# A change to a kernel

A Trainium2 kernel in Tile. Each change is traced through the code before it is run; then its result is given, and at the end why.

## The inputs

From the reference program:

~~~python
D_MODEL = 1024
BATCH = 1
SEQ = 512
DEPTH = 2
N_META = 16
N_MIXERS = 2
EXPAND = 2
D_INNER = EXPAND * D_MODEL
RMS_EPS = 1e-6
N_RWKV_LAYERS = (DEPTH + 1) // 2
N_MLA_LAYERS = DEPTH // 2
RWKV_HEAD = 64
RWKV_HEADS = D_INNER // RWKV_HEAD
DECAY_LORA = 64
AAA_LORA = 64
RWKV_WIDTHS = (D_INNER, D_INNER, D_INNER, D_INNER, DECAY_LORA, AAA_LORA)
N_LERP = len(RWKV_WIDTHS)
RWKV_IN = sum(RWKV_WIDTHS)
GN_EPS = 64e-5
MLA_HEADS = 16
QK_NOPE = 128
QK_ROPE = 64
V_HEAD = 128
Q_LORA = 512
KV_LORA = 256
MLA_IN = Q_LORA + KV_LORA + QK_ROPE + D_INNER
ROPE_THETA = 10000.0
Q_BLOCK = 128
kernel_name = "hybrid_rwkv7_mla_meta_sandwich"
_drawn_inputs = setup_inputs
def setup_inputs(seed: int = 0) -> dict:
    key = jax.random.key(seed)
    ks = jax.random.split(key, 24)
    f32 = jnp.float32
    nrm = lambda k, shape, s: jax.random.normal(k, shape, f32) * s
    NR, NM = N_RWKV_LAYERS, N_MLA_LAYERS
    return {
        "x": nrm(ks[0], (BATCH, SEQ, D_MODEL), 1.0),
        "meta_tokens": nrm(ks[1], (N_META, D_MODEL), 1.0),
        "norm_pre": 1.0 + nrm(ks[2], (DEPTH, D_MODEL), 0.02),
        "norm_post": 1.0 + nrm(ks[3], (DEPTH, D_MODEL), 0.02),
        "rwkv_mu": jax.random.uniform(ks[4], (NR, N_LERP, D_MODEL), f32),
        "rwkv_w_in": nrm(ks[5], (NR, D_MODEL, RWKV_IN), D_MODEL ** -0.5),
        "rwkv_w0": -2.0 + nrm(ks[6], (NR, D_INNER), 0.5),
        "rwkv_w2": nrm(ks[7], (NR, DECAY_LORA, D_INNER), 0.5 * DECAY_LORA ** -0.5),
        "rwkv_a0": nrm(ks[8], (NR, D_INNER), 0.1),
        "rwkv_a2": nrm(ks[9], (NR, AAA_LORA, D_INNER), 0.5 * AAA_LORA ** -0.5),
        "rwkv_k_k": 0.85 + nrm(ks[10], (NR, D_INNER), 0.05),
        "rwkv_k_a": 1.0 + nrm(ks[11], (NR, D_INNER), 0.05),
        "rwkv_r_k": nrm(ks[12], (NR, D_INNER), 0.1),
        "rwkv_ln_w": 1.0 + nrm(ks[13], (NR, D_INNER), 0.02),
        "rwkv_ln_b": nrm(ks[14], (NR, D_INNER), 0.02),
        "rwkv_w_out": nrm(ks[15], (NR, D_INNER, D_MODEL), D_INNER ** -0.5),
        "mla_w_in": nrm(ks[16], (NM, D_MODEL, MLA_IN), D_MODEL ** -0.5),
        "mla_q_norm": 1.0 + nrm(ks[17], (NM, Q_LORA), 0.02),
        "mla_w_q_up": nrm(ks[18], (NM, Q_LORA, MLA_HEADS * (QK_NOPE + QK_ROPE)), Q_LORA ** -0.5),
        "mla_kv_norm": 1.0 + nrm(ks[19], (NM, KV_LORA), 0.02),
        "mla_w_kv_up": nrm(ks[20], (NM, KV_LORA, MLA_HEADS * (QK_NOPE + V_HEAD)), KV_LORA ** -0.5),
        "mla_w_out": nrm(ks[21], (NM, D_INNER, D_MODEL), D_INNER ** -0.5),
    }
def setup_inputs(seed=0):
    import zlib
    import numpy as np
    out = dict(_drawn_inputs(seed))
    spreads = {}
    factors = {'rwkv_k_k': 3.247,
     'rwkv_ln_w': 2.969,
     'mla_q_norm': 5.321,
     'mla_kv_norm': 3.479,
     'rwkv_ln_b': 3.634}
    for name, (base, spread) in spreads.items():
        noise = np.random.default_rng([zlib.crc32(name.encode()), seed]).standard_normal(out[name].shape)
        drawn = base * np.exp(spread * noise) if base else spread * noise
        out[name] = __import__('jax').numpy.asarray(drawn.astype(out[name].dtype))
    for name, factor in factors.items():
        out[name] = (out[name] * factor).astype(out[name].dtype)
    return out
~~~

## The kernel

This version passes the check below. Parts that the changes do not touch are left out, as marked.

~~~python
from contextlib import ExitStack
import concourse.bass as bass
import concourse.tile as tile
from concourse import mybir
F32 = mybir.dt.float32
F32R = mybir.dt.float32r
F16 = mybir.dt.float16
AF = mybir.ActivationFunctionType
ALU = mybir.AluOpType
PSUM = bass.MemoryType.PSUM
D = 1024
DI = 2048
T = 528
NM = 16
KT = 8
NP = 16
HT = 264
RMS_EPS = 1e-6
GN_EPS = 64e-5
KAPPA = 0.6065306597126334
class Par:
# ... lines 22 to 24 left out
    def add(cls, name, w):
# ... lines 26 to 37 left out
        self.pool, self.bufs, self.rings = pool, bufs, {}
    def tile(self, shape, dt, name, tag=None):
        t = self.pool.tile(list(shape), dt, name=name, tag=tag or name)
        ring = self.rings.setdefault(tag or name, [])
        if len(ring) >= self.bufs:
            Places.prior[t.tensor.name] = ring[-self.bufs]
        ring.append(t.tensor.name)
        return t
class K:
    def __init__(self, ctx, tc, a):
        self.ctx, self.tc, self.nc, self.a = ctx, tc, tc.nc, a
        self.uid = 0
    def nm(self, s):
        self.uid += 1
        return f"{s}_{self.uid}"
    def pool(self, name, bufs, space=None, ctx=None):
        kw = {} if space is None else {"space": space}
        return Places((ctx or self.ctx).enter_context(self.tc.tile_pool(name=name, bufs=bufs, **kw)), bufs)
    def consts(self):
        nc = self.nc
        cp = self.cp = self.pool("consts", 1)
        self.par = cp.tile([128, Par.n], F32, name="par")
        self.ones, self.ident, self.center = (cp.tile([128, 128], F32, name=n) for n in ("ones", "ident", "center"))
        self.bones = cp.tile([128, 128], F32R, name="bones")
        self.omka = cp.tile([128, NP], F32, name="omka")
        nc.gpsimd.memset(self.ones, 1.0)
        for name, x in (("eps_gn", GN_EPS), ("one", 1.0), ("eps_rms", RMS_EPS)):
            t = cp.tile([128, 1], F32, name=name)
            setattr(self, name, t)
            nc.gpsimd.memset(t, x)
    def load(self, nc):
        nc.sync.dma_start(self.par, self.a["par"])
        yield
        nc.sync.dma_start(self.ident, self.a["cst"][:, 0:128])
# ... lines 72 to 75 left out
        nc.vector.tensor_scalar(self.omka, self.par[:, o : o + w], -1.0, 1.0, ALU.mult, ALU.add)
        nc.vector.tensor_copy(self.bones, self.center)
        nc.vector.scalar_tensor_tensor(self.center, self.center, -1.0 / 64, self.ident, ALU.mult, ALU.add)
# ... lines 79 to 82 left out
    def split(self, hi, lo, x):
# ... lines 84 to 89 left out
        self.flow, self.name = flow, name
# ... lines 91 to 94 left out
class Flow:
    TICK, BUSY = 10.24 / 3, 3060
    SLACK = 0.0
    AHEAD, SPARE = 0.25, 0.35
# ... lines 99 to 105 left out
        self.ring, self.before, self.closed, self.read = {}, {}, {}, {}
# ... lines 107 to 110 left out
        self.waiting, self.done = [], False
        self.cut = {}
# ... lines 113 to 142 left out
    def takers(self):
        while True:
# ... lines 145 to 147 left out
            yield from self.waiting.pop(0)
    def keys(self, x):
        name = x.tensor.name
        cut = self.cut.get(name)
# ... lines 152 to 160 left out
    def until(self, *keys):
        return lambda: all(k in self.events for k in keys)
    @staticmethod
    def cost(eng, method, out, ins, point):
# ... lines 165 to 167 left out
        if eng == "tensor":
# ... lines 169 to 172 left out
            r = w.shape[0] / 128
            if method == "transpose":
                return [(n / 1.2e3, m / 1.2e3, 2 * n * r)]
# ... lines 176 to 182 stand in the diff
        small = all(x.dtype == F16 for x in [out, *ins])
        if eng == "vector":
            fast = method in ("tensor_copy", "tensor_scalar") and ins[0].space != PSUM or small and method == "tensor_tensor"
            return 0.07 + 0.055 * point + n * (0.52e-3 if fast else 1.06e-3)
        if eng == "scalar":
            return (0.05 if ins[0].space == PSUM else 0.095) + 0.08 * point + n * 0.83e-3
        if eng == "gpsimd":
# ... lines 190 to 195 left out
    def lag(self, before, eng):
        return 0.0 if before == eng else 2.4 if before == "sync" else self.LAGS.get((before, eng), 0.06)
# ... lines 198 to 225 left out
    def issue(self, step, i, t):
        op = step.pop(i)
        eng = getattr(self.real, op.eng)
        for method, args, kw in op.calls:
            getattr(eng, method)(*args, **kw)
        if op.eng == "tensor":
            for run, fill, cols in op.cost:
# ... lines 233 to 240 left out
                part = 1.0 if i == j else (j * self.TICK - self.fill) / run
# ... lines 242 to 262 left out
    def hungry(self, t):
# ... lines 264 to 266 left out
        spare = (i + 1) * self.TICK - t - need / rate
        return need > 0 and -0.2 < spare < self.SPARE
    def run(self, stages):
        stages = [[g, None, None] for g in stages]
        while True:
# ... lines 272 to 307 left out
            _, i, j = best
# ... lines 309 to 311 left out
class Op:
    def __init__(self, eng, call, cost, outs, ins, reads, banks):
        self.eng, self.calls, self.cost, self.outs, self.ins, self.reads, self.banks = eng, [call], cost, outs, ins, reads, banks
        self.events, self.closes = [], []
        self.wide = eng == "tensor" and cost[0][2] >= 256
def bc(m, n):
    return m.unsqueeze(1).to_broadcast([m.shape[0], n, m.shape[1]])
def chunks(t):
    return t[:, NM:T].rearrange("p (c t) -> p c t", t=64), t[:, 0:NM]
H0, H1 = slice(0, 64), slice(64, 128)
class Layer0:
    def __init__(self, g, cx, flow, feed):
        self.g, self.feed = g, feed
        self.nc = self.flow = flow
        for n, m in (("v", NP), ("c", NP), ("a", NP), ("yr", NP)):
            setattr(g, "d_" + n, [g.dp((128, T), n) for _ in range(m)])
# ... lines 328 to 334 stand in the diff
        self.mI, self.mS = m[:, 0, :], m[:, 1, :]
        self.mL = [m[:, 2 + i, :] for i in range(6)]
        self.mQ, self.id16 = m[:, 8, :], m[:, 9, :]
    def tl(self, bufs, shape, tag, dt=F32):
        return self.l[bufs].tile(list(shape), dt, name=self.g.nm(tag), tag=tag)
    def psum(self, tag, cols, bufs):
        return self.flow.psum(self.g.banks[tag], (128, cols), self.g.nm(tag), tag, bufs)
    def one(self):
        return self.psum("pw", 512, 4)
# ... lines 344 to 352 stand in the diff
        out = [(q, v, slice(b, e)) for (q, v), (b, e) in zip(self.two(), HALVES)]
        for part in (hi, lo):
            for q, v, ts in out:
                nc.tensor.matmul(v, self.g.bones, part[:, ts], start=part is hi, stop=part is lo)
        return out
    def tables(self):
        nc = self.nc
        yield self.flow.until("x")
        yield from self.g.load(nc)
# ... lines 362 to 364 left out
            yield
            nc.vector.tensor_copy(self.masks[:, 5 * i : 5 * i + 5], raw.rearrange("p (m t) -> p m t", t=64))
            yield
# ... lines 368 to 377 stand in the diff
            xs.append(wide[2 * k + 1][:, 0:T])
            nc.sync.dma_start(xs[k], a["xt"][k])
            nc.vector.memset(self.u[k][:, 0:1], 0.0)
            if k == KT - 1:
                nc.event("x")
# ... lines 383 to 389 stand in the diff
                nc.scalar.activation(part[k], xs[k], AF.Square)
            else:
                sq = tl(1, (128, T), ("c", "a")[k % 2])
                nc.scalar.activation(sq, xs[k], AF.Square)
                yield
                (nc.gpsimd if k in (3, 5) else nc.vector).tensor_tensor(part[k % 2], part[k % 2], sq, ALU.add)
            yield
        out = self.two()
        for i in range(2):
            for (q, v), (b, e) in zip(out, HALVES):
                nc.tensor.matmul(v, g.ones, part[i][:, b:e], start=(i == 0), stop=(i == 1))
            yield
        rstd = tl(1, (128, T), "ysq")
        for (q, v), (b, e) in zip(out, HALVES):
            nc.scalar.activation(rstd[:, b:e], v, AF.Ln, bias=g.eps_rms, scale=1.0 / D)
# ... lines 405 to 408 left out
        for k in range(KT):
# ... lines 410 to 412 left out
            nc.gpsimd.tensor_tensor(self.dx[k], u[:, :T], u[:, 1:], ALU.subtract)
            nc.event(("u", k))
            yield
        self.places += [self.spare, tl(1, (128, T), "ysq", F32R)]
        nc.event("u")
        yield
# ... lines 419 to 431 stand in the diff
        pools = {4: g.xkp, 5: g.xrp, 1: g.xkp, 0: g.xrp}
        yield self.flow.until("norm")
        for c in (2, 4, 5, 3, 1, 0):
            if c in late:
                yield self.flow.until(late[c])
            for k in range(lane, KT, 2):
                yield self.flow.until("u" if k == KT - 1 else ("u", k))
                xc = tl(1, (128, T), ("sq", "inv")[lane])
                nc.vector.scalar_tensor_tensor(xc, self.dx[k], g.p(f"mu{c}", k), self.u[k][:, 1:], ALU.mult, ALU.add)
                yield
                if c == 3:
                    h, l = tl(2, (128, T), "k", F32R), tl(2, (128, T), "r", F32R)
                    nc.scalar.activation(h, xc, AF.Copy)
                    nc.vector.tensor_tensor(l, xc, h, ALU.subtract)
# ... lines 446 to 460 left out
    def order(self):
        o = [("v", j) for j in range(NP)]
        i, j, n = ORDER
        s = o[:i] + [("lora", 4)] + o[i:j] + [("lora", 5)] + o[j:n]
# ... lines 465 to 467 left out
        return s + [("g", j) for j in range(NP)]
    def units(self):
        base = {"v": 32, "k": 16, "r": 0, "g": 48, "lora": 60}
# ... lines 471 to 477 stand in the diff
        yield from self.multiply(o[:3], ("pg", "pw", "pw"))
        for n, x in enumerate(o[3:]):
            kind, j = x
            early = kind == "lora" or n % 2 and (kind == "v" or kind == "g" and ("within", NP - 1, 1) in flow.events and (j < 10 or ("finish", NP - 1) in flow.events))
            yield from self.multiply([x], ("pw" if early else "pg",))
# ... lines 483 to 486 left out
    def multiply(self, group, where):
        g, nc, flow = self.g, self.nc, self.flow
# ... lines 489 to 492 left out
        for i in range(2):
            for kk in range(4):
                k = 4 * i + kk
                for (kind, j), out in zip(group, outs):
# ... lines 497 to 499 left out
                    whi, wlo = (t[:, kk * 128 : kk * 128 + 128] for t in self.feed.W[((kind, j), i)])
                    for h, (b, e) in enumerate(HALVES):
# ... lines 502 to 510 left out
    def evacuate(self, dst, out, f=AF.Copy, **kw):
        nc = self.nc
        for (q, v), (b, e) in zip(out, HALVES):
# ... lines 514 to 520 stand in the diff
        yield
    def out_k(self, p, out):
        if p >= 2:
            yield self.flow.until(("prepare", p - 2))
# ... lines 525 to 532 left out
    def out_lora(self, c, out):
        nc, tl = self.nc, self.tl
        full = tl(1, (128, T), "P")
        self.evacuate(full, out, AF.Tanh if c == 4 else AF.Copy)
        yield
        hi = tl(2, (128, T), "o", F32R)
# ... lines 539 to 545 left out
        g, nc, tl, flow = self.g, self.nc, self.tl, self.flow
# ... lines 547 to 599 left out
    def out_g(self, p, out):
        g, nc, tl = self.g, self.nc, self.tl
        if p < 8:
            x, s = (g.xrp.tile([128, T], F32, name=g.nm("gx"), tag=f"x{z}{p}") for z in "hl")
        else:
            x = tl(1, (128, T), ("sq", "inv")[p % 2])
# ... lines 606 to 614 stand in the diff
        yield
        nc.scalar.activation(s, s, AF.Exp, scale=-1.0)
        (nc.gpsimd if p < 8 else nc.vector).tensor_tensor(s, s, x, ALU.mult)
# ... lines 618 to 620 left out
    def gate(self):
        g, nc, tl = self.g, self.nc, self.tl
        ys = []
        yield self.flow.until(("prepare", NP - 1))
        for p in range(NP):
# ... lines 626 to 631 left out
            _, s = self.later.pop(0)
# ... lines 633 to 652 left out
    def place_y(self, p):
        g = self.g
        pool, k = (g.xrp, p) if p < 8 else (g.xkp, p - 8)
        g.Y[p] = [pool.tile([128, T], F32R, name=g.nm("y"), tag=f"x{z}{k}") for z in "hl"]
# ... lines 657 to 665 left out
    def prepare(self):
        g, nc, tl = self.g, self.nc, self.tl
        yield self.flow.until(("lerps", 0), ("lerps", 1), "decays2")
        for p in range(NP):
# ... lines 670 to 674 left out
            if p >= 2:
                yield self.flow.until(("sides", p - 2))
            yield self.flow.until(("v", p))
            vx = tl(2, (128, T), "vx")
            nc.sync.dma_start(vx, g.d_v[p])
            yield self.flow.until(("project", p))
            s = self.st[p]
            k, r = s["k"], s["r"]
# ... lines 683 to 689 stand in the diff
                nc.last(q)
            yield
            nc.scalar.activation(inv, inv, AF.Ln)
            nc.scalar.activation(inv, inv, AF.Exp, scale=-0.5)
            yield
            P = tl(1, (128, 9, 65), "P")
            nc.gpsimd.memset(P[:, :, 0:1], 1.0)
            cm, c0 = chunks(c)
            nc.scalar.activation(P[:, 1:9, 1:65], cm, AF.Exp, scale=-KAPPA)
            nc.scalar.activation(P[:, 0, 1 : NM + 1], c0, AF.Exp, scale=-KAPPA)
# ... lines 700 to 706 stand in the diff
            tmp = tl(1, (128, T), "sq")
            nc.gpsimd.tensor_scalar(tmp, at, g.p("k_a", p), g.omka[:, p : p + 1], ALU.mult, ALU.add)
            yield
# ... lines 710 to 713 left out
            kk = inv
            nc.vector.scalar_tensor_tensor(kk, k, g.p("k_k", p), inv, ALU.mult, ALU.mult)
            if p >= 1:
                yield self.flow.until(("sides", p - 1), ("products", p - 1))
            if p == 2:
                yield self.flow.until(("v", NP - 1))
# ... lines 720 to 729 stand in the diff
                    nc.vector.tensor_tensor(KB[hs, 1:9, z, :], xm[hs], ym[hs], ALU.mult)
# ... lines 731 to 749 stand in the diff
            nc.event(("prepare", p))
            yield
    def within(self):
        for p in range(NP):
# ... lines 754 to 761 stand in the diff
    def sides(self):
        for p in range(NP):
            yield self.flow.until(("prepared", p))
            if p == 1:
                yield self.flow.until(("v", NP - 1))
            if p >= 2:
                yield self.flow.until(("recur", p - 2))
            yield from self.side(p)
# ... lines 770 to 778 left out
        self.Lb = self.tl(1, (128, 9, 128), "Lb", F16)
# ... lines 780 to 789 left out
    def invert(self, lane):
        flow = self.flow
        if lane == 0:
            yield from self.blocks()
            for n in ("Tm", "Mh", "Q"):
                setattr(self, n, self.tl(1, (128, 9, 64), n, F16))
            for t in (self.Tm, self.Mh, self.Q):
                flow.cut[t.tensor.name] = CUT * 64
            for t in (self.Mb, self.Qb, self.Lb, *self.X):
                flow.cut[t.tensor.name] = CUT * 128
            flow.cut[self.Xs.tensor.name] = CUT * 32
            flow.events.add("blocks")
        yield flow.until("blocks")
        for p in range(NP):
            yield flow.until(("products", p))
            yield from self.inverse(p, lane)
    def products(self, p):
        g, nc, tl = self.g, self.nc, self.tl
# ... lines 808 to 818 stand in the diff
            qs = [self.one() for _ in range(2)]
# ... lines 820 to 826 stand in the diff
                    nc.vector.tensor_tensor(dst, src, bc(m, 4), ALU.mult)
                    if n == 2:
                        nc.last(qs[i])
                    yield
        gm = []
# ... lines 832 to 848 stand in the diff
        KB, vx = s["KB"], s["vx"]
        SV = s["SV"] = tl(2, (128, 9, 2, 64), "SV")
        KBt = s["KBt"] = tl(2, (128, 9, 128), "KBt")
        nc.gpsimd.memset(SV[H0, 0, 0, :], 0.0)
        nc.gpsimd.memset(SV[H1, 0, 1, :], 0.0)
        def swap(out, t0):
            for hs, other in ((H0, H1), (H1, H0)):
                nc.tensor.matmul(out[other], vx[hs, t0 : t0 + 64], g.center[hs, hs], start=True, stop=True)
        q = self.one()
        swap(q[:, 0:64], 0)
        nc.tensor.transpose(q[:, 128:256], KB[:, 0].rearrange("p s t -> p (s t)"), g.ident)
        nc.scalar.activation(SV[H0, 0, 1, :], q[H0, 0:64], AF.Copy)
        nc.scalar.activation(SV[H1, 0, 0, :], q[H1, 0:64], AF.Copy)
        nc.scalar.activation(KBt[:, 0, :], q[:, 128:256], AF.Copy)
# ... lines 863 to 865 left out
        qv = q.rearrange("p (c t) -> p c t", t=64)
# ... lines 867 to 875 left out
        for c in (0, 4):
            q = self.one()
            qv = q.rearrange("p (c t) -> p c t", t=128)
            for i in range(4):
                nc.tensor.transpose(qv[:, i, :], KB[:, c + i + 1].rearrange("p s t -> p (s t)"), g.ident)
            yield
            nc.scalar.activation(KBt[:, c + 1 : c + 5, :], qv, AF.Copy)
            nc.last(q)
            yield
        nc.event(("sides", p))
        yield
    def inverse(self, p, lane):
        nc = self.nc
        c0, c1 = ((0, CUT), (CUT, 9))[lane]
# ... lines 890 to 899 stand in the diff
            nc.vector.tensor_tensor(Qb[hs, :, hs], Mb[hs, :, hs], bc(self.mQ[hs], nn), ALU.mult)
        yield
        def product(rhs, *lhs, n=64):
            q = self.one()
            qv = q[:, 0 : nn * n].rearrange("p (c t) -> p c t", t=n)
            for ci in range(nn):
                for i, l in enumerate(lhs):
                    nc.tensor.matmul(qv[:, ci, :], l[:, ci, :], rhs(ci), start=(i == 0), stop=(i == len(lhs) - 1))
            return q, qv
        def half(v, b, i):
            return v.rearrange("p (c o b) -> p c o b", o=2, b=b)[:, :, i, :]
        flat = lambda t: t.rearrange("p c t -> p (c t)")
        I = self.id16
        q, v = product(lambda ci: I, Mb)
# ... lines 914 to 942 left out
        q, v = product(lambda ci: Tm[:, ci, :], Mb, Lb)
        yield
        for hs in (H0, H1):
            nc.scalar.activation(Tb[hs, :, hs], Tm[hs], AF.Copy)
        for hs in (H0, H1):
            nc.vector.tensor_tensor(Eb[hs, :, hs], bc(self.id16[hs], nn), v[hs], ALU.subtract)
        nc.last(q)
        yield
        q, v = product(lambda ci: I, Tb)
        nc.scalar.activation(Q, v, AF.Copy)
# ... lines 953 to 982 stand in the diff
                for hs, h in heads:
# ... lines 984 to 1009 stand in the diff
    def recur(self):
        nc, tl = self.nc, self.tl
        for p in range(NP):
            yield self.flow.until(("chunk", p, 0))
            Y = self.st[p]["Y"]
            small = lambda: self.psum("pc", 512, 1)
            for cs in ((1, 2, 3, 4), (5, 6, 7)):
                yp = self.psum("py", 512, 1)
                for i, ci in enumerate(cs):
                    if ci == CUT:
                        yield self.flow.until(("within", p, 1))
                    def taken(y):
# ... lines 1022 to 1030 stand in the diff
            if ci == 0:
                yield flow.until(("within", p, 0), ("sides", p), ("v", NP - 1))
                if p >= 2:
                    yield flow.until(("finish", p - 2))
                self.st[p]["Y"] = tl(2, (128, T), "Y")
            else:
# ... lines 1037 to 1049 stand in the diff
            yield self.flow.until(("prepare", p))
            yield self.flow.until(("recur", p))
            Y = self.st[p]["Y"]
            sq = tl(1, (128, T), "ysq")
# ... lines 1054 to 1060 stand in the diff
                    nc.sync.dma_start(bv, g.d_b[p])
                nc.scalar.activation(rs[:, ts], v, AF.Ln, bias=g.eps_gn, scale=1.0 / 64)
                nc.last(q)
# ... lines 1064 to 1066 left out
            nc.vector.scalar_tensor_tensor(Y, Y, g.p("ln_w", p), rs, ALU.mult, ALU.mult)
            yield
            nc.vector.scalar_tensor_tensor(Y, Y, g.p("ln_b", p), bv, ALU.add, ALU.add)
            nc.sync.dma_start(g.d_yr[p], Y)
# ... lines 1071 to 1081 left out
AHEAD = 36
ORDER = (5, 6, 14)
CUT = 4
EXP_LN = "natural_log_exp_and_others"
EXP_TANH = "exp_and_others"
class Feed:
    def __init__(self, g, flow, ctx):
        self.g, self.nc, self.flow = g, flow, flow
        self.units, self.raw, self.W = ([], []), {}, {}
        self.held, self.next, self.spare = {}, [0, 0], {}
# ... lines 1092 to 1094 left out
    def add(self, key, src, slots, base=0):
# ... lines 1096 to 1100 left out
        self.held[n] = key
    def load(self, z):
        nc, flow, units = self.nc, self.flow, self.units[z]
        if z:
            yield flow.until("heads")
        held, n = {}, 0
        yield flow.until("x")
        for u, src, _, _ in units:
# ... lines 1109 to 1111 left out
                raw = lambda: self.rawp[z].tile([128, 512], F32, name=self.g.nm("wraw"), tag="wraw")
# ... lines 1113 to 1122 left out
    def third(self, keys, *place):
        for u in keys[2::3]:
            self.spare[u] = place
    def split(self, z):
        nc, flow = self.nc, self.flow
        for u, _, n, before in self.units[z]:
# ... lines 1129 to 1134 left out
            hi, lo = (self.pools[n].tile([128, 512], F32R, name=self.g.nm("w"), tag=f"w{z}{n}")[:, 0 : raw.shape[1]] for z in "hl")
# ... lines 1136 to 1141 left out
class Layer1:
    def __init__(self, g, ctx, flow, feed):
        self.g, self.ctx, self.feed = g, ctx, feed
# ... lines 1145 to 1151 left out
    def switch(self, cx):
        g, nc, flow = self.g, self.nc, self.flow
        yield flow.until("gemm0", "gated", "finished")
        cx.close()
        cp = g.pool("cc", 1)
# ... lines 1157 to 1174 left out
        self.m, self.u, self.sums = {}, {}, {}
# ... lines 1176 to 1184 left out
        self.feed.rawp[1] = g.pool("graw", WRAW)
# ... lines 1186 to 1206 left out
    def units(self):
        a, add = self.g.a, self.feed.add
# ... lines 1209 to 1217 left out
        place = lambda: self.tp.tile([128, 512], F32, name=self.g.nm("wraw"), tag="wraw")
        self.feed.third([u[0] for u in self.feed.units[0] if u[0][0][0] in "oi"][12:], place, "layer1")
# ... lines 1220 to 1242 left out
        nc, flow = self.nc, self.flow
# ... lines 1244 to 1263 left out
    def gemm(self):
        g, nc, flow = self.g, self.nc, self.flow
        Y = g.Y
# ... lines 1267 to 1275 left out
        g.wide = ExitStack()
# ... lines 1277 to 1320 left out
        O = self.O
# ... lines 1322 to 1335 left out
    def out_o(self, j, out):
# ... lines 1337 to 1345 left out
        else:
            sq = self.tp.tile([128, T], F32, name=self.g.nm("sq"), tag=f"sq{j % 2}")
# ... lines 1348 to 1351 left out
    def out_half(self, j, h, out):
# ... lines 1353 to 1357 left out
        sq = self.tp.tile([128, HT], F32, name=self.g.nm("sqh"), tag=f"sqh{j}{h}")
        nc.scalar.activation(sq, v, AF.Square)
        self.sums[j, h] = sq
# ... lines 1361 to 1369 left out
    def chain(self, h):
        g, nc, flow = self.g, self.nc, self.flow
# ... lines 1372 to 1384 left out
        for j in range(KT):
# ... lines 1386 to 1389 left out
            sq = self.tp.tile([128, HT], F32, name=g.nm("sqn"), tag=f"sqn{h}{j % 2}")
# ... lines 1391 to 1399 left out
        for j in range(KT):
# ... lines 1401 to 1405 left out
            hi, lo = (t[:, b:e] for t in self.u[j])
# ... lines 1407 to 1414 left out
    def latent_kv(self):
        g, nc, flow = self.g, self.nc, self.flow
        yield flow.until("latents")
        raw, sq = [self.sg(8 + j) for j in range(2)], [self.sg(2 + j) for j in range(2)]
# ... lines 1419 to 1437 left out
        for j in range(2):
            x = raw[j]
            nc.vector.scalar_tensor_tensor(x, x, g.p("kv_norm", j), rs, ALU.mult, ALU.mult)
            hi, lo = self.ckv[j] = self.xr(4 + j)
# ... lines 1442 to 1450 left out
    def rope_k(self):
        g, nc, flow = self.g, self.nc, self.flow
# ... lines 1453 to 1466 left out
        hi, lo = self.krope = self.xr(6)
# ... lines 1468 to 1471 left out
    def latent_q(self):
        g, nc, flow = self.g, self.nc, self.flow
        raw, sq = [], []
# ... lines 1475 to 1498 left out
        for j in range(4):
            x = raw[j][:, NM:]
            nc.vector.scalar_tensor_tensor(x, x, g.p("q_norm", j), rs[:, NM:], ALU.mult, ALU.mult)
            hi, lo = self.cq[j] = self.xr(j)
# ... lines 1503 to 1508 left out
    def head_wv(self, t):
        nc, flow = self.nc, self.flow
# ... lines 1511 to 1514 left out
        V = self.V[t] = [x.rearrange("p (k c) -> p k c", c=256) for x in self.pair("V", 1024)]
        for kts in ((1, 2), (3, 4), (0,)):
            q = self.bank()
            for i, kt in enumerate(kts):
                t0 = 0 if kt == 0 else NM + 128 * (kt - 1)
# ... lines 1520 to 1529 left out
            if kts[0]:
                v = q.rearrange("p (k c) -> p k c", c=256)
                hi, lo = (x[:, kts[0] - 1 : kts[0] + 1, :] for x in V)
            else:
                v, v0 = q[0:NM, 0:256], self.V0[t % 2]
                hi, lo = v0[0:NM], v0[32 : 32 + NM]
# ... lines 1536 to 1542 left out
        nc, flow = self.nc, self.flow
# ... lines 1544 to 1556 left out
    def head_qn(self, h):
        nc, flow = self.nc, self.flow
# ... lines 1559 to 1563 left out
        hi, lo = self.q[h] = self.pair("q", 512)
# ... lines 1565 to 1570 left out
        nc, flow = self.nc, self.flow
# ... lines 1572 to 1582 left out
        nc, flow = self.nc, self.flow
# ... lines 1584 to 1604 left out
        nc, flow = self.nc, self.flow
        q = self.bank("pb")
        yield from self.steps([(("gate", j), [q])], range(KT), self.u, lambda k: (), ((NM, T),))
# ... lines 1608 to 1614 left out
        nc, flow = self.nc, self.flow
# ... lines 1616 to 1626 left out
        g, nc, flow = self.g, self.nc, self.flow
        self.P = {}
# ... lines 1629 to 1658 left out
                p = self.P[h, i] = self.hp.tile([128, n], F32, name=g.nm("P"), tag=f"P{i}{z}")
# ... lines 1660 to 1666 left out
    def values(self):
        g, nc, flow = self.g, self.nc, self.flow
        for h in range(NP):
            vc = slice(128 * (h % 2), 128 * (h % 2) + 128)
            PT = {}
            for kt in (4, 3, 2, 1, 0):
# ... lines 1673 to 1683 left out
                if kt:
                    hi, lo = PT[kt] = [self.hp.tile([128, n], F32R, name=self.g.nm("PT"), tag=f"PT{z}{kt}") for z in "hl"]
                else:
                    p0 = self.P0
                    hi, lo = p0[0:NM], p0[64 : 64 + NM]
# ... lines 1689 to 1694 left out
            V = self.V[h // 2]
            o = self.bank("pc")
            for kt in range(1, 5):
                cs = slice(128 * (kt - 1), 512)
# ... lines 1699 to 1710 left out
    def parts(self):
        g, nc, flow = self.g, self.nc, self.flow
        for h in range(NP):
# ... lines 1714 to 1718 left out
            lo = g.xrp.tile([128, 512], F32R, name=g.nm("O"), tag=f"x{z}{k}")
# ... lines 1720 to 1728 left out
        g, nc, flow = self.g, self.nc, self.flow
# ... lines 1730 to 1739 left out
    def out_p(self, j, q):
        g, nc, flow = self.g, self.nc, self.flow
        yield flow.until("parts")
        m = self.m[j] = self.sg(j)[:, 0:512]
        nc.scalar.activation(m, q, AF.Copy, scale=g.p("norm_post1", j))
# ... lines 1745 to 1748 left out
        else:
            sq = self.qk.tile([128, 512], F32, name=g.nm("sq"), tag="kh")
# ... lines 1751 to 1754 left out
    def out_p_half(self, h, q):
        g, nc = self.g, self.nc
        v, ts = q[:, 0:256], slice(256 * h, 256 * h + 256)
        if h == 0:
            self.m[7] = self.sg(7)[:, 0:512]
        sq = self.sums[8, h] = self.qk.tile([128, 256], F32, name=g.nm("sq"), tag="kl")
# ... lines 1761 to 1767 left out
    def closing(self, h):
        g, nc, flow = self.g, self.nc, self.flow
        yield flow.until(("last", h), "recall")
        ts = slice(256 * h, 256 * h + 256)
# ... lines 1772 to 1789 left out
def build(tc, a):
    with ExitStack() as ctx, ExitStack() as cx:
# ... lines 1792 to 1799 left out
        g.Y = {}
        flow = Flow(g.nc)
        feed = Feed(g, flow, ctx)
# ... lines 1803 to 1833 left out
def trig():
# ... lines 1835 to 1837 left out
    inv = np.exp(f(-math.log(10000.0)) * np.arange(32, dtype=f) / f(32))
# ... lines 1839 to 1841 left out
def prep(inputs):
# ... lines 1843 to 1856 left out
    src = {"norm_pre0": f("norm_pre")[0], "norm_pre1": f("norm_pre")[1], "norm_post0": f("norm_post")[0],
# ... lines 1858 to 1873 left out
    tiles = lambda b, n: b + np.arange(n * 128).reshape(n, 128)
# ... lines 1875 to 1900 left out
~~~

## The check

Each version is built for the chip and then run in the instruction-level simulator with its race detector on. The run must end, and the outputs must be finite and agree with the reference within bounds. A version can fail by a data race, a semaphore race, a deadlock, NaN or inf, wrong values, a read of memory that it has not written, or a refusal by the build. The simulator fills memory that was never written with NaN and refuses most reads of bytes that still belong to an earlier tile. Tile gives a tile its slot at its first write; tiles of one tag take their slots in the order in which the code first writes them, while other ready work may be reordered; a deadlock over slots is found when the kernel is built.

## Change 1, to the kernel above

~~~diff
--- before.py
+++ after.py
@@ -176,7 +176,7 @@
             if w.dtype == F32:
                 if m == 64 and out.base_partition():
                     return [(0.02, m / 1.2e3, 2 * n * r)]
-                return [(n / 1.2e3, m / 1.2e3, (2 if m > 64 else 1) * n * r)] * 2
+                return [(n / 1.2e3, m / 1.2e3, n * r)] * 2
             if w.dtype == F32R:
                 return [(n / 2.4e3, m / 1.2e3, n * r)]
             return [(n / 2.4e3, 0.025, n * r)]
@@ -328,7 +328,7 @@
         g.d_xg = [[g.dp((128, T), "xg") for _ in range(KT)] for _ in range(2)]
         g.d_y = [[g.dp((128, T), "y") for _ in range(NP)] for _ in range(2)]
         g.d_b = [g.dp((128, T), "b") for _ in range(NP)]
-        self.l = {n: g.pool(f"b{n}", n, ctx=cx) for n in (1, 2, 3, 4)}
+        self.l = {n: g.pool(f"b{n}", n, ctx=cx) for n in (1, 2, 3)}
         self.st = {}
         nc = g.nc
         self.masks = m = self.l[1].tile([128, 10, 64], F16, name="masks", tag="masks")
@@ -344,9 +344,10 @@
     def two(self, tag="pw"):
         qs = [self.psum(tag, 512, 4 if tag == "pw" else 2) for _ in HALVES]
         return [(q, q[:, 0:HT]) for q in qs]
-    def headsum(self, x, high, low, eng):
+    def headsum(self, x, high, eng, low=None):
         nc = self.nc
-        hi, lo = self.tl(1, (128, T), high, F32R), self.tl(1, (128, T), low, F32R)
+        hi = self.tl(1, (128, T), high, F32R)
+        lo = self.tl(1, (128, T), low, F32R) if low else x.bitcast(F32R)
         nc.scalar.activation(hi, x, AF.Copy)
         eng.tensor_tensor(lo, x, hi, ALU.subtract)
         yield
@@ -368,10 +369,9 @@
     def norm(self):
         g, nc, a, tl = self.g, self.nc, self.g.a, self.tl
         wide = []
-        for bufs, tag, n in ((2, "SV", 2), (2, "KBt", 2), (3, "MR", 2), (1, "KB", 2), (3, "ALR", 3), (3, "ALR", 3)):
+        for bufs, tag, n in ((2, "SV", 2), (2, "KBt", 2), (2, "MR", 2), (1, "KB", 2), (3, "ALR", 4), (3, "ALR", 4)):
             t = tl(bufs, (128, 576 * n), tag)
             wide += [t[:, 576 * i : 576 * i + 576] for i in range(n)]
-        wide += [tl(2, (128, 529), "vx") for _ in range(2)]
         xs, self.u = [], []
         for k in range(KT):
             self.u.append(wide[2 * k][:, 0 : T + 1])
@@ -383,7 +383,7 @@
             yield
         self.dx = xs
         self.place()
-        part = [tl(1, (128, T), "P"), tl(2, (128, T), "gx")]
+        part = [tl(1, (128, T), "P"), tl(1, (128, T), "gx")]
         nc.scalar.preload_act_table_set(EXP_LN)
         for k in range(KT):
             if k < 2:
@@ -419,13 +419,12 @@
     def place(self):
         tl, R = self.tl, F32R
         wide = []
-        for bufs, tag, n in ((2, "SV", 2), (2, "KBt", 2), (3, "MR", 2), (3, "MR", 2), (3, "ALR", 3)):
+        for bufs, tag, n in ((2, "SV", 2), (2, "KBt", 2), (2, "MR", 2), (3, "ALR", 4), (2, "Qf", 2), (2, "Qf", 2)):
             t = tl(bufs, (128, 576 * n), tag, R)
             wide += [t[:, 576 * i : 576 * i + T] for i in range(n)]
-        qf = [tl(3, (128, T), "Qf", R) for _ in range(3)]
-        self.lora = {4: qf[0], 5: tl(1, (128, T), "bvl", R)}
-        self.spare = wide.pop(10)
-        self.places = wide + qf[1:] + [tl(2, (128, T), "Y", R) for _ in range(2)]
+        self.lora = {4: wide.pop(10), 5: wide.pop(10)}
+        self.places = wide + [tl(1, (128, T), "bvl", R), tl(2, (128, T), "Y", R)]
+        self.spare = tl(2, (128, T), "Y", R)
     def lerps(self, lane):
         g, nc, tl = self.g, self.nc, self.tl
         late = {1: ("lora", 4), 0: ("lora", 5)}
@@ -471,7 +470,7 @@
         o = self.order()
         for x, i in [(x, i) for i in range(2) for x in o[:3]] + [(x, i) for x in o[3:] for i in range(2)]:
             self.feed.add((x, i), self.g.a["wr"][base[x[0]] + x[1]][:, 512 * i : 512 * i + 512], 3)
-        self.feed.third([u[0] for u in self.feed.units[0][:AHEAD]], lambda: self.tl(1, (128, 512), "yl"))
+        self.feed.third([u[0] for u in self.feed.units[0][:AHEAD]], lambda: self.tl(1, (128, 512), "X1"))
     def gemm(self):
         o, flow = self.order(), self.flow
         yield self.flow.until(("x", 2, 0))
@@ -514,7 +513,7 @@
             nc.scalar.activation(dst[:, b:e], v, f, **kw)
             nc.last(q)
     def out_v(self, j, out):
-        o = self.tl(2, (128, T), "gx")
+        o = self.tl(1, (128, T), "gx")
         self.evacuate(o, out)
         self.nc.sync.dma_start(self.g.d_v[j], o)
         self.nc.event(("v", j))
@@ -606,9 +605,8 @@
         self.evacuate(x, out)
         yield
         if p >= 8:
-            if p >= 10:
-                yield self.flow.until(("gate", p - 2))
-            s = tl(2, (128, T), "gx")
+            yield self.flow.until(("gate", p - 2) if p >= 10 else ("sides", NP - 1), ("prepare", NP - 1))
+            s = tl(2, (128, T), "vx")
         nc.scalar.activation(s, x, AF.Exp, scale=-1.0)
         yield
         nc.scalar.activation(s, s, AF.Ln, bias=g.one)
@@ -683,7 +681,7 @@
             sq = tl(1, (128, T), "sq")
             nc.scalar.activation(sq, k, AF.Square, scale=g.p("k_k", p))
             yield
-            sums = yield from self.headsum(sq, "inv", "P", nc.gpsimd)
+            sums = yield from self.headsum(sq, "inv", nc.gpsimd, "P")
             inv = tl(1, (128, T), "inv")
             for q, v, ts in sums:
                 nc.vector.tensor_scalar(inv[:, ts], v, 1e-24, None, ALU.max)
@@ -700,7 +698,7 @@
             yield
             IP = c
             nc.scalar.activation(IP, c, AF.Exp, scale=KAPPA)
-            PC = s["PC"] = tl(4, (128, 9), "PC")
+            PC = s["PC"] = tl(3, (128, 9), "PC")
             nc.gpsimd.tensor_copy(PC[:, 0:1], P[:, 0, NM : NM + 1])
             nc.gpsimd.tensor_copy(PC[:, 1:9].unsqueeze(2), P[:, 1:9, 64:65])
             yield
@@ -720,10 +718,13 @@
             if p >= 3:
                 yield self.flow.until(("recur", p - 3))
             KB = s["KB"] = tl(1, (128, 9, 2, 64), "KB")
-            ALR = s["ALR"] = tl(3, (128, 9, 3, 64), "ALR")
+            ALR = s["ALR"] = tl(3, (128, 9, 4, 64), "ALR")
             nc.gpsimd.memset(KB[:, 0, :, NM:64], 0.0)
-            nc.gpsimd.memset(ALR[:, 0, :, NM:64], 0.0)
-            yield
+            nc.gpsimd.memset(ALR[:, 0, 0:2, NM:64], 0.0)
+            yield
+            for hs, z in ((H0, 3), (H1, 2)):
+                nc.gpsimd.memset(ALR[hs, :, z, :], 0.0)
+                yield
             for x, y, s0 in ((tmp, IP, 1), (kk, at, 0)):
                 (xm, x0), (ym, y0) = chunks(x), chunks(y)
                 for hs, z in ((H0, s0), (H1, 1 - s0)):
@@ -731,19 +732,20 @@
                     nc.gpsimd.tensor_tensor(KB[hs, 0, z, 0:NM], x0[hs], y0[hs], ALU.mult)
                     yield
             xm, x0 = chunks(kk)
-            for hs, z, eng in ((H0, 0, nc.vector), (H1, 2, nc.gpsimd)):
+            for hs, z, eng in ((H0, 0, nc.vector), (H1, 1, nc.gpsimd)):
                 eng.tensor_tensor(ALR[hs, 1:9, z, :], xm[hs], P[hs, 1:9, 0:64], ALU.mult)
                 nc.gpsimd.tensor_tensor(ALR[hs, 0, z, 0:NM], x0[hs], P[hs, 0, 0:NM], ALU.mult)
                 yield
             xm, x0 = chunks(r)
-            nc.vector.tensor_tensor(ALR[:, 1:9, 1, :], xm, P[:, 1:9, 1:65], ALU.mult)
-            nc.gpsimd.tensor_tensor(ALR[:, 0, 1, 0:NM], x0, P[:, 0, 1 : NM + 1], ALU.mult)
-            yield
+            for hs, z in ((H0, 2), (H1, 3)):
+                nc.vector.tensor_tensor(ALR[hs, 1:9, z, :], xm[hs], P[hs, 1:9, 1:65], ALU.mult)
+                nc.gpsimd.tensor_tensor(ALR[hs, 0, z, 0:NM], x0[hs], P[hs, 0, 1 : NM + 1], ALU.mult)
+                yield
             s["vx"] = vx
             nc.vector.scalar_tensor_tensor(r, r, g.p("r_k", p), tmp, ALU.mult, ALU.mult)
             nc.event(("prepared", p))
             yield
-            for q, v, ts in (yield from self.headsum(r, "P", "inv", nc.gpsimd)):
+            for q, v, ts in (yield from self.headsum(r, "P", nc.gpsimd, "inv")):
                 nc.vector.tensor_tensor(r[:, ts], v, vx[:, ts], ALU.mult)
                 nc.last(q)
             nc.sync.dma_start(g.d_b[p], r)
@@ -754,8 +756,8 @@
             yield self.flow.until(("prepared", p))
             if p == 1:
                 yield self.flow.until(("v", NP - 1))
-            if p >= 3:
-                yield self.flow.until(("recur", p - 3))
+            if p >= 2:
+                yield self.flow.until(("recur", p - 2))
             yield from self.products(p)
             self.nc.event(("products", p))
             yield
@@ -808,11 +810,13 @@
         s = self.st[p]
         KB, ALR, vx = s["KB"], s["ALR"], s["vx"]
         mI, mS = self.mI, self.mS
-        MR = s["MR"] = tl(3, (128, 9, 2, 64), "MR")
-        M = s["Qf"] = tl(3, (128, 9, 64), "Qf")
-        self.flow.cut[M.tensor.name] = CUT * 64
+        MR = s["MR"] = tl(2, (128, 9, 2, 64), "MR")
+        M = s["Qf"] = tl(2, (128, 9, 128), "Qf")
+        self.flow.cut[M.tensor.name] = CUT * 128
         nc.gpsimd.memset(MR[:, 0, :, NM:64], 0.0)
-        nc.gpsimd.memset(M[:, 0, NM:64], 0.0)
+        for hs, other in ((H0, H1), (H1, H0)):
+            nc.gpsimd.memset(M[hs, :, other], 0.0)
+            nc.gpsimd.memset(M[hs, 0, hs.start + NM : hs.stop], 0.0)
         flat = lambda t: t.rearrange("p s t -> p (s t)")
         for c0 in (1, 5):
             cs = slice(c0, c0 + 4)
@@ -820,7 +824,7 @@
             qv = [q.rearrange("p (c s t) -> p c s t", c=4, t=64) for q in qs]
             for j in range(4):
                 for i, hs in enumerate((H0, H1)):
-                    nc.tensor.matmul(qv[i][:, j, :, :], flat(KB[hs, c0 + j]), ALR[hs, c0 + j, i : i + 2, :], start=True, stop=True)
+                    nc.tensor.matmul(qv[i][:, j, :, :], flat(KB[hs, c0 + j]), ALR[hs, c0 + j, i:4:2, :], start=True, stop=True)
             yield
             for i in range(2):
                 for n, (dst, src, m) in enumerate(self.masked(i, M, MR, ALR, cs, qv[i])):
@@ -832,17 +836,17 @@
         for i, hs in enumerate((H0, H1)):
             q = self.one()
             gm.append((q, q[:, 0 : 2 * NM].rearrange("p (s t) -> p s t", t=NM)))
-            nc.tensor.matmul(gm[i][1], flat(KB[hs, 0]), ALR[hs, 0, i : i + 2, 0:NM], start=True, stop=True)
+            nc.tensor.matmul(gm[i][1], flat(KB[hs, 0]), ALR[hs, 0, i:4:2, 0:NM], start=True, stop=True)
         yield
         for i, (q, v) in enumerate(gm):
-            for dst, src, m in self.masked(i, M[:, :, 0:NM], MR[:, :, :, 0:NM], ALR[:, :, :, 0:NM], 0, v.unsqueeze(1)):
+            for dst, src, m in self.masked(i, M, MR, ALR, 0, v.unsqueeze(1), NM):
                 nc.vector.tensor_tensor(dst, src.rearrange("p c t -> p (c t)"), m[:, 0:NM], ALU.mult)
             nc.last(q)
         yield
-    def masked(self, i, M, MR, ALR, cs, qv):
-        hs, other, z = ((H0, H1, 0), (H1, H0, 2))[i]
-        return ((M[hs, cs, :], qv[hs, :, i, :], self.mS[hs]), (MR[:, cs, i, :], qv[:, :, 1 - i, :], self.mI),
-                (ALR[other, cs, z, :], qv[other, :, i, :], self.mS[other]))
+    def masked(self, i, M, MR, ALR, cs, qv, n=64):
+        hs, other = ((H0, H1), (H1, H0))[i]
+        return ((M[hs, cs, hs.start : hs.start + n], qv[hs, :, 0, :], self.mS[hs]), (MR[:, cs, i, 0:n], qv[:, :, 1, :], self.mI),
+                (ALR[other, cs, i, 0:n], qv[other, :, 0, :], self.mS[other]))
     def side(self, p):
         g, nc, tl = self.g, self.nc, self.tl
         s = self.st[p]
@@ -890,10 +894,11 @@
         nn = c1 - c0
         M = self.st[p]["Qf"][:, c0:c1]
         Mb, Qb, Lb, Mh, Tm, Q = (t[:, c0:c1] for t in (self.Mb, self.Qb, self.Lb, self.Mh, self.Tm, self.Q))
-        nc.scalar.activation(Mh, M, AF.Copy)
-        yield
         for hs in (H0, H1):
-            nc.gpsimd.tensor_tensor(Lb[hs, :, hs], M[hs], Mh[hs], ALU.subtract)
+            nc.scalar.activation(Mh[hs], M[hs, :, hs], AF.Copy)
+        yield
+        for hs in (H0, H1):
+            nc.gpsimd.tensor_tensor(Lb[hs, :, hs], M[hs, :, hs], Mh[hs], ALU.subtract)
             nc.vector.tensor_tensor(Mb[hs, :, hs], Mh[hs], bc(self.id16[hs], nn), ALU.add)
             yield
         for hs in (H0, H1):
@@ -953,30 +958,34 @@
         nc.last(q)
         yield
         q, v = product(lambda ci: Q[:, ci, :], Eb)
-        nc.vector.scalar_tensor_tensor(M, v, -1.0, Q, ALU.mult, ALU.subtract)
+        for hs in (H0, H1):
+            nc.vector.scalar_tensor_tensor(M[hs, :, hs], v[hs], -1.0, Q[hs], ALU.mult, ALU.subtract)
         nc.last(q)
         nc.event(("within", p, lane))
         yield
     def chunk(self, p, ci, small, xs, y, taken):
         nc, tl = self.nc, self.tl
         s = self.st[p]
-        ALR, SV, KBt, MR, Qf = (s[x] for x in ("ALR", "SV", "KBt", "MR", "Qf"))
+        ALR, SV, KBt, MR = (s[x] for x in ("ALR", "SV", "KBt", "MR"))
         PC = s["PC"][:, ci : ci + 1]
         n = NM if ci == 0 else 64
         heads = ((H0, 0), (H1, 1))
+        flat = lambda t: t.rearrange("p s t -> p (s t)")
+        def own(x, h, n=64):
+            return x[(H0, H1)[h], h * n : h * n + n]
         q = small()
-        x = q[:, 0:64]
-        nc.tensor.matmul(x[H0], ALR[:, ci, 0, :], SV[:, ci, 0, :], start=True, stop=True)
-        nc.tensor.matmul(x[H1], ALR[:, ci, 2, :], SV[:, ci, 1, :], start=True, stop=True)
-        nc.vector.tensor_copy(xs, x)
+        x = q[:, 0:128]
+        nc.tensor.matmul(x, flat(ALR[:, ci, 0:2]), flat(SV[:, ci]), start=True, stop=True)
+        nc.vector.tensor_copy(xs[H0], own(x, 0))
+        nc.scalar.activation(xs[H1], own(x, 1), AF.Copy)
         if ci < 8:
             nc.last(x)
         if ci:
-            v = y() if ci < 8 else q[:, 64:128]
-            for hs, h in heads:
-                nc.tensor.matmul(v[hs], SV[hs, ci, h, :], ALR[hs, ci, 1, 0:n], start=True, stop=(ci == 8))
+            v = y() if ci < 8 else q[:, 128:256]
+            nc.tensor.matmul(v, flat(SV[:, ci]), flat(ALR[:, ci, 2:4]), start=True, stop=(ci == 8))
             if ci == 8:
-                nc.scalar.activation(s["Y"][:, T - 64 :], v, AF.Copy)
+                for hs, h in heads:
+                    nc.scalar.activation(s["Y"][hs, T - 64 :], own(v, h), AF.Copy)
                 nc.last(q)
             if ci < 8:
                 sd = tl(2, (128, 64), "sd")
@@ -984,26 +993,23 @@
                     nc.gpsimd.tensor_tensor(sd[hs], SV[hs, ci, h, :], PC[hs].to_broadcast([64, 64]), ALU.mult)
         yield
         x = small()[:, 0:64]
-        for hs in (H0, H1):
-            nc.tensor.matmul(x[hs], Qf[hs, ci, :], xs[hs], start=True, stop=True)
+        nc.tensor.matmul(x, s["Qf"][:, ci, :], xs, start=True, stop=True)
         for hs, h in heads:
             nc.scalar.activation(SV[hs, ci, h, :], x[hs], AF.Copy)
         nc.last(x)
         yield
         if ci < 8:
-            x = small()[:, 0:64]
-            nc.tensor.matmul(x[H0], KBt[:, ci, 0:64], SV[:, ci, 0, :], start=True, stop=True)
-            nc.tensor.matmul(x[H1], KBt[:, ci, 64:128], SV[:, ci, 1, :], start=True, stop=True)
+            x = small()[:, 0:128]
+            nc.tensor.matmul(x, KBt[:, ci, :], flat(SV[:, ci]), start=True, stop=True)
             for hs, h in heads:
                 if ci:
-                    nc.vector.scalar_tensor_tensor(SV[hs, ci + 1, h, :], x[hs], PC[hs], sd[hs], ALU.mult, ALU.add)
+                    nc.vector.scalar_tensor_tensor(SV[hs, ci + 1, h, :], own(x, h), PC[hs], sd[hs], ALU.mult, ALU.add)
                 else:
-                    nc.vector.tensor_scalar(SV[hs, ci + 1, h, :], x[hs], PC[hs], None, ALU.mult)
+                    nc.vector.tensor_scalar(SV[hs, ci + 1, h, :], own(x, h), PC[hs], None, ALU.mult)
             nc.last(x)
         if ci in (0, 8):
             v = y()
-        for hs, h in heads:
-            nc.tensor.matmul(v[hs], SV[:, ci, h, :], MR[:, ci, h, 0:n], start=(ci in (0, 8)), stop=True)
+        nc.tensor.matmul(v, flat(SV[:, ci]), MR[:, ci, :, 0:n], start=(ci in (0, 8)), stop=True)
         taken(v)
         nc.event(("chunk", p, ci))
         yield
@@ -1022,9 +1028,11 @@
                         if ci == cs[-1]:
                             n = 64 * len(cs)
                             t0 = NM + 64 * (cs[0] - 1)
-                            nc.scalar.activation(Y[:, t0 : t0 + n], yp[:, 0:n], AF.Copy)
+                            yv = yp[:, 0 : 2 * n].rearrange("p (c s t) -> p c s t", s=2, t=64)
+                            for h, hs in enumerate((H0, H1)):
+                                nc.scalar.activation(Y[hs, t0 : t0 + n].rearrange("p (c t) -> p c t", t=64), yv[hs, :, h, :], AF.Copy)
                             nc.last(yp)
-                    yield from self.chunk(p, ci, small, tl(2, (128, 64), "xs"), lambda: yp[:, 64 * i : 64 * i + 64], taken)
+                    yield from self.chunk(p, ci, small, tl(2, (128, 64), "xs"), lambda: yp[:, 128 * i : 128 * i + 128], taken)
     def ends(self, ci):
         nc, tl, flow = self.nc, self.tl, self.flow
         for p in range(NP):
@@ -1037,13 +1045,17 @@
                 yield flow.until(("chunk", p, 7))
             Y = self.st[p]["Y"]
             def taken(y):
-                if ci == 0:
-                    nc.scalar.activation(Y[:, 0:NM], y, AF.Copy)
-                else:
-                    nc.vector.tensor_tensor(Y[:, T - 64 :], Y[:, T - 64 :], y, ALU.add)
+                n = 64 if ci else NM
+                for h, hs in enumerate((H0, H1)):
+                    v = y[hs, h * n : h * n + n]
+                    if ci == 0:
+                        nc.scalar.activation(Y[hs, 0:NM], v, AF.Copy)
+                    else:
+                        nc.vector.tensor_tensor(Y[hs, T - 64 :], Y[hs, T - 64 :], v, ALU.add)
+                if ci:
                     nc.event(("recur", p))
                 nc.last(y)
-            yield from self.chunk(p, ci, self.one, tl(2, (128, 64), "xs"), lambda: self.one()[:, 0 : 64 if ci else NM], taken)
+            yield from self.chunk(p, ci, self.one, tl(2, (128, 64), "xs"), lambda: self.one()[:, 0 : 128 if ci else 2 * NM], taken)
     def finish(self):
         g, nc, tl = self.g, self.nc, self.tl
         for p in range(NP):
@@ -1054,7 +1066,7 @@
             nc.scalar.activation(sq, Y, AF.Square)
             yield
             rs = None
-            for q, v, ts in (yield from self.headsum(sq, "bvl", "yl", nc.gpsimd)):
+            for q, v, ts in (yield from self.headsum(sq, "bvl", nc.gpsimd)):
                 if rs is None:
                     rs = tl(1, (128, T), "ysq")
                     bv = tl(1, (128, T), "bvl")
~~~

### Trace

1. The hunks, in order.
- `cost`: an estimate for F32 matmuls used to order work.
- Pools: `b4` is gone; `PC` goes from 4 buffers to 3.
- `headsum`: `low` becomes optional; without it, `lo = x.bitcast(F32R)`.
- `norm` and `place`: tags `MR` (3 to 2 buffers), `ALR` (3 to 4 columns), `Qf` (3 to 2 buffers, twice as wide), `vx`, `gx`, `Y`, `bvl`.
- `units`: raw weights use tag `X1` in place of `yl`.
- `out_v`: `gx` has 1 buffer. `out_g`: `s` moves to `vx`, with new waits.
- `prepare`, `within`, `products`, `masked`: the ALR layout is (A0, A1, R0, R1), `Qf` is block diagonal, and the wait is `recur p-2`.
- `inverse`, `chunk`, `recur`, `ends`: full 128-wide matmuls whose diagonal blocks are read.
- `finish`: `headsum` without `low`.

2. ALR layout. H0 z=0 and H1 z=1 receive `kk*P`; H0 z=2 and H1 z=3 receive `r*P`; H0 z=3 and H1 z=2 are zeroed over all 9 chunks. H1 z=0 and H0 z=1 come from `masked`, `ALR[other, cs, i, 0:n]`. The `i:4:2` slice gives z=0,2 for H0 and z=1,3 for H1, so each head reads its own A and R. In chunk 0, columns 16 to 63 of z=0,1 are zeroed on all partitions. The same columns of H0 z=2 and H1 z=3 stay unwritten, but `products` reads only `0:NM` there, and the R read in `chunk` stands under `if ci:`. No unwritten byte is read.

3. `masked`. KB puts b in rows H0 and k in H1 for head 0, and the reverse for head 1. Thus `qv[hs,:,0]` is b by A, going to `M[hs, cs, hs]`; `qv[other,:,0]` is k by A; `qv[:,:,1]` is R. For `cs = 0`, `v.unsqueeze(1)` is [128,1,2,16]; the rearranged source is [64,16] and the destination `M[hs,0,hs.start:hs.start+16]` is [64,16]. These agree.

4. `Qf`. `M[hs, :, other]` and columns 16 to 63 of each diagonal block of chunk 0 are zeroed. Chunks 1 to 8 get their diagonal blocks from `masked`. `inverse` reads and rewrites only `M[hs,:,hs]`, so the off-diagonal blocks stay zero and one matmul over 128 rows gives both heads. The cut of 4*128 elements follows the new row of 128.

5. `chunk`. The first product is [128,128] by [128,128]; `own(x,0)` is H0 columns 0:64 and `own(x,1)` is H1 columns 64:128, the two right blocks. The R product pairs the state with r and the v rows of SV with the zeroed part of z=2,3. Could those SV rows be unwritten? `ends` waits for `("sides", p)` before chunk 0, so they are filled. The state rows for ci come from chunk ci-1. `KBt[:,ci,:]` by SV has right diagonal blocks too.

6. PSUM. `yp` holds four slices of 128 fp32, exactly 2 KiB. Chunk 1 opens with `start=True` and adds with `start=False`; chunk 2's `start=True` clears the bank's bits only after both. The Trainium skill's PSUM page says TensorE writes land in issue order and that the clear touches bits, not data, so finished slices survive. For ci=8 the two outputs lie in one bank at 0:128 and 128:256, each a closed group, then `y()` is a fresh bank. VectorE reads H0 and ScalarE H1 of x; they are different quadrants.

7. Output shapes. The last matmul writes `v`, [128,128] or [128,32], from `MR[:, ci, :, 0:n]`, [128,2,n]. The counts agree, 2n columns; whether the builder minds 2-D against 3-D is not shown. `taken` for ci=0 reads `y[hs, 16h:16h+16]`; for ci=8, 64h; `recur` reads `yv[hs,:,h,:]` with 2n of 512 or 384 columns. All match.

8. `headsum` in `finish`. `hi` is copied from x, then x becomes x-hi in place as F32R, then the matmuls read both. The next `ysq` tile, `rs`, is written only from the finished sums, and `sq` has no later use. The element-wise in-place form has identical addresses for input and output.

9. Early tiles. `norm` needs 16: 2+2+2+2+4+4. `place` makes 14; two pops at index 10 take both halves of the first `Qf` tile for lora, leaving 12, plus `bvl` and `Y`, then `spare` and `ysq`: 16. Slots: MR norm in 0, place in 1; `products(0)` takes 0 and `products(1)` waits for `("v", 15)`. `Qf` first tile is lora, taken by `products(0)` after `"decays2"` is awaited in `prepare`; the second waits for v. `ALR` #2 waits at `p == 2`. `SV` and `KBt` #1 wait in `sides`, `Y` in `ends`. `bvl` and `ysq` are next used in `finish(0)`, after v. When lora[5] is last read is left out.

10. `MR` and `Qf` with 2 buffers. `products(p)` waits for `recur p-2`, after that p's last reads. `prepare(p+1)` waits for `products(p)`, and nothing in `recur(p-2)` waits for p. No cycle.

11. `PC` with 3 buffers. Its write in `prepare(p)` precedes the `recur p-3` wait; the earlier waits guarantee only `recur p-4`. May it block? A copy that lacks its slot waits for the `chunk(p-3, ·)` readers. Those need `xs`, `sd`, banks and p-3's tiles, none produced by `prepare(p)` after PC. Other ready work may pass, so this costs delay, not a cycle visible in print.

12. `out_g`, p from 8. `s` takes `vx` after `sides 15` and `prepare 15`, so both slots are past their readers; p from 10 waits for `gate p-2`, freeing one. A question: `x` takes `sq` or `inv` before that wait, and `prepare(15)` uses these tags. If g 8 arrived first, `x` would hold `sq` while waiting for `prepare(15)`. Eight g units come first, after k and r 15, and `out_k` keeps k 15 behind `prepare(13)`. Any guard in the unprinted end of `gemm` is not visible, so this stays a possible deadlock, dependent on pace.

13. `X1`. The twelve early raw tiles share the slot that the name suggests belongs to `self.X`. The order against `blocks` is in omitted lines. If `blocks` writes first, the raw loads would stall; nothing printed shows it.

14. Space. ALR adds 6912 bytes, `Qf` 2304; MR saves 4608, `gx` about 2112, `yl` about 2112, others little. Growth is about 0.3 KiB; the total cannot be formed. `tl(4, …)` has only the `PC` user in print, and all three `headsum` callers are updated.

15. Weighing. The arithmetic, coverage, banks and slots rotate consistently. The risks are the hold of `sq` in step 12 and the `X1` order in step 13, both possible deadlocks and neither shown. The riskiest new access is the full-height SV read against R, closed by the memsets of `ALR[hs, :, z, :]` and by `("sides", p)`. The forecast is a pass.

Verdict before the run: it passes the check (chance of passing: 72 in 100).

### Result

The version deadlocked.

~~~text
DeadlockException: Deadlock detected!
Tile wraw_1207_5584 (needed by I-5612, InstDMACopy from kernel.py::230) is waiting for a slot of tag 'wraw' of pool 'wraw' (bufs=2); all of that tag's slots are held by wraw_1108_5026, wraw_1125_5136.
Tile PC_1195_5524 (needed by I-5532, InstTensorCopy from kernel.py::230) is waiting for a slot of tag 'PC' of pool 'b3' (bufs=3); all of that tag's slots are held by PC_1082_4851, PC_829_3493, PC_936_4097.
If the tiles on a line above must be live at the same time, raise bufs= for their tag or give some of them another tag.
  line 1908, in kernel: with tile.TileContext(nc) as tc:
~~~

## Trying a fix

The copy `PC[:, 0:1]` (I-5532) of PC_1195 needs one of 3 slots, held by PC_829, PC_936 and PC_1082, the tiles of the three pairs before it. Step 11 saw this wait and dismissed it. With `tl(3, …)`, PC of pair p takes the slot of pair p-3, yet its copies are issued before `until(("recur", p - 3))`, so `chunk(p-3, ·)` may still have readers to issue. With 4 slots the `recur p-4` reached one pair earlier covered them. The later readers likely queue behind banks and weights, hence the stalled wraw_1207; that link rests on omitted lines. One repair is to issue the first write after the last readers. `P` stays intact until `headsum(r, "P", …)`, so the copies can follow the existing wait, keeping 3 slots.

~~~diff
--- before.py
+++ after.py
@@ -699,7 +699,4 @@
             IP = c
             nc.scalar.activation(IP, c, AF.Exp, scale=KAPPA)
-            PC = s["PC"] = tl(3, (128, 9), "PC")
-            nc.gpsimd.tensor_copy(PC[:, 0:1], P[:, 0, NM : NM + 1])
-            nc.gpsimd.tensor_copy(PC[:, 1:9].unsqueeze(2), P[:, 1:9, 64:65])
             yield
             tmp = tl(1, (128, T), "sq")
@@ -718,4 +715,7 @@
             if p >= 3:
                 yield self.flow.until(("recur", p - 3))
+            PC = s["PC"] = tl(3, (128, 9), "PC")
+            nc.gpsimd.tensor_copy(PC[:, 0:1], P[:, 0, NM : NM + 1])
+            nc.gpsimd.tensor_copy(PC[:, 1:9].unsqueeze(2), P[:, 1:9, 64:65])
             KB = s["KB"] = tl(1, (128, 9, 2, 64), "KB")
             ALR = s["ALR"] = tl(3, (128, 9, 4, 64), "ALR")
~~~

After `("recur", p - 3)` every reader of the tile that holds the slot has been issued, so the copies wait only for earlier work. `chunk` reads PC after `("prepared", p)`, still later, and the ALR products read the same columns of `P`. No space or wait is added. The wraw line should go as a consequence. Left are the `sq` hold of step 12 and the `X1` order of step 13, which this deadlock may have hidden; a pass is more likely than not. Chance of passing: 77 in 100.

The patched version was refused by the build.

~~~text
DOES NOT COMPILE: [INTERNAL_ERROR] [NCC_INLA001] Unhandled exception with message: === BIR verification failed ===
Reason: Instruction output is consumed by FP32r matmult I-4221 but is not rounded to FP32r
Instruction: I-4182
Opcode: Activation
Instruction Source: (Activation: I-4182)Source Kernel "kernel:"File "kernel.py",line 230
Output index: 0
Argument AP:
Access Pattern: [[528,128],[1,528]]
Offset: 0
Memory Location: {ysq_953_4165}@SB<0,129408>(128x2112)#Internal DebugInfo: <ysq_953_4165||[128, 528]>
[cut]
~~~

### A second try, on top of the first

The first fault is gone: the slots were granted and the back end now refuses a second one that the deadlock hid. Activation I-4182 writes ysq_953_4165, and FP32r matmul I-4221 reads that same memory location. It is `AF.Square` of `sq` in `finish`: the changed call passes no `low`, so `lo = x.bitcast(F32R)` makes the matmul read the F32 tile itself. The subtraction rounds its output, but the earlier unrounded writer is also judged. Step 8 weighed only addresses. Writing the square as F32R would lose the low part, so `lo` needs its own F32R tile. Tag `gx` has its size and, in print, no user after the last `out_v`; `ends` waits for `("v", NP - 1)` before `finish` can follow. The default of `low` goes too.

~~~diff
--- before.py
+++ after.py
@@ -345,8 +345,8 @@
         qs = [self.psum(tag, 512, 4 if tag == "pw" else 2) for _ in HALVES]
         return [(q, q[:, 0:HT]) for q in qs]
-    def headsum(self, x, high, eng, low=None):
+    def headsum(self, x, high, eng, low):
         nc = self.nc
         hi = self.tl(1, (128, T), high, F32R)
-        lo = self.tl(1, (128, T), low, F32R) if low else x.bitcast(F32R)
+        lo = self.tl(1, (128, T), low, F32R)
         nc.scalar.activation(hi, x, AF.Copy)
         eng.tensor_tensor(lo, x, hi, ALU.subtract)
@@ -1067,5 +1067,5 @@
             yield
             rs = None
-            for q, v, ts in (yield from self.headsum(sq, "bvl", nc.gpsimd)):
+            for q, v, ts in (yield from self.headsum(sq, "bvl", nc.gpsimd, "gx")):
                 if rs is None:
                     rs = tl(1, (128, T), "ysq")
~~~

The matmuls then read only tiles whose sole writer outputs F32R, and `sq` is left as plain F32. The `gx` slot exists already at 2112 bytes, so space stays as it is, and its last `out_v` reader is issued before the first `finish`; each later user follows the previous matmuls. An unprinted user of `gx` or another refusal behind this one is possible. Slots were granted in the last run and the new order differs little, so a pass is likely. Chance of passing: 83 in 100.

The patched version passed the check.

The run confirms both patches together in the simulator; the version was not run on a chip. They cure the faults for the check. Given up are the early `PC` copies, which now also wait for `("recur", p - 3)`, and the in-place `lo` of `finish`, though `yl` stays removed. That banks and weights held the old readers back was a guess at left-out lines, and no run tests it. The `x` hold in `out_g` is untouched.

## Why change 1 failed

A tile's first write waits for a slot of its tag, which the deadlock message states. Before the change the fourth slot protected the copies, since the wait that covers its last readers was already behind them. The way back from those readers to the copy is not named; it may be the Pool stream, which runs both the copies and the `sd` multiply, but no run tests that.

The second rule comes from the refusal: an Activation whose output an FP32r matmul consumes must round to FP32r, and a later rounded write to the same tile does not excuse an earlier F32 Activation. The separate `lo` tile protected `finish` before.

On a chip. The build stops while the instructions are being ordered, so no program exists and nothing reaches a chip.

The trace in hindsight. Step 11 went wrong. It found the very gap, "the earlier waits guarantee only `recur p-4`", then closed it with "Other ready work may pass, so this costs delay". It searched for a data dependence on the new copy and never asked which engine runs the old tile's readers. The gap was already exposed; what was missing was a proof that the readers of pair p-3 could be issued while the copy waited.

Step 8 missed the second fault. It asked whether in-place addresses agree, not which instructions write the tile that the FP32r matmuls read; `AF.Square` writes it as plain F32.

Step 14 holds: 9216 bytes added less 8832 saved is 384, and the little that `PC` and `vx` save brings the growth to about 0.3 KiB. Step 15 falls with steps 8 and 11.

The possible deadlocks of steps 12 and 13 did not appear: the patched version passed with the `out_g` order and the `X1` tag unchanged.

To carry over. When a tag loses a buffer, find the last reader of the tile now n places back and an event, awaited before the new tile's first write, that covers it; a wait placed after that write does not count. Without such an event, call the gap mere delay only after showing that no path, through data, slots or the order of an engine's work, makes the old readers wait for the new write. When a matmul reads a tile as FP32r, above all through a bitcast, check the output dtype of each instruction that writes that tile.
